# Recurrent-group norm weights applied on GpSimd during attention, and the last gate-projection units reordered around the pool change

A Trainium2 kernel in Tile, reviewed for correctness before it was run.

## The reference

~~~python
import jax, jax.numpy as jnp
from jax import lax
import numpy as np
D_MODEL = 2048
BATCH = 1
SEQ = 512
DEPTH = 1
N_HEADS = 8
N_KV_HEADS = 2
HEAD_DIM = 128
ATTN_WIDTH = N_HEADS * HEAD_DIM
KV_WIDTH = N_KV_HEADS * HEAD_DIM
Q_BLOCK = 128
ROPE_THETA = 10000.0
ROPE_PAIRS = HEAD_DIM // 4
GRID_W = 64
LRU_WIDTH = D_MODEL // 2
LRU_BLOCKS = 8
LRU_BW = LRU_WIDTH // LRU_BLOCKS
LRU_C = 8.0
CONV_W = 4
CONV_PAD = (2, 1)
MIX_WIDTH = ATTN_WIDTH + LRU_WIDTH
IN_WIDTH = ATTN_WIDTH + 2 * KV_WIDTH + ATTN_WIDTH + 2 * LRU_WIDTH
SPLITS = (ATTN_WIDTH,
          ATTN_WIDTH + KV_WIDTH,
          ATTN_WIDTH + 2 * KV_WIDTH,
          2 * ATTN_WIDTH + 2 * KV_WIDTH,
          2 * ATTN_WIDTH + 2 * KV_WIDTH + LRU_WIDTH)
EPS = 1e-6
kernel_name = "hymba_griffin_axialrope_hybrid_block"
def rms_norm(x, w):
    xf = x.astype(jnp.float32)
    y = xf * lax.rsqrt(jnp.mean(xf * xf, axis=-1, keepdims=True) + EPS)
    return (y * w.astype(jnp.float32)).astype(x.dtype)
def axial_rope_tables(seq_len):
    rows = seq_len // GRID_W
    row = jnp.repeat(jnp.arange(rows, dtype=jnp.float32), GRID_W)
    col = jnp.tile(jnp.arange(GRID_W, dtype=jnp.float32), rows)
    inv_freq = ROPE_THETA ** (-jnp.arange(ROPE_PAIRS, dtype=jnp.float32) / ROPE_PAIRS)
    ang_r = row[:, None] * inv_freq[None, :]
    ang_c = col[:, None] * inv_freq[None, :]
    return jnp.cos(ang_r), jnp.sin(ang_r), jnp.cos(ang_c), jnp.sin(ang_c)
def rope_half(x, cos, sin):
    c = cos[None, :, None, :]
    s = sin[None, :, None, :]
    x1, x2 = jnp.split(x, 2, axis=-1)
    return jnp.concatenate([x1 * c - x2 * s, x2 * c + x1 * s], axis=-1)
def apply_axial_rope(x, tables):
    cr, sr, cc, sc = tables
    xf = x.astype(jnp.float32)
    x_row, x_col = jnp.split(xf, 2, axis=-1)
    out = jnp.concatenate([rope_half(x_row, cr, sr), rope_half(x_col, cc, sc)], axis=-1)
    return out.astype(x.dtype)
def attention_group(q, k, v, q_norm_w, k_norm_w):
    B, S, _ = q.shape
    G = N_HEADS // N_KV_HEADS
    tables = axial_rope_tables(S)
    q = rms_norm(q.reshape(B, S, N_HEADS, HEAD_DIM), q_norm_w)
    k = rms_norm(k.reshape(B, S, N_KV_HEADS, HEAD_DIM), k_norm_w)
    q = apply_axial_rope(q, tables)
    k = apply_axial_rope(k, tables)
    v = v.reshape(B, S, N_KV_HEADS, HEAD_DIM)
    scale = HEAD_DIM ** -0.5
    nb = S // Q_BLOCK
    q_blocks = q.reshape(B, nb, Q_BLOCK, N_KV_HEADS, G, HEAD_DIM).transpose(1, 0, 3, 4, 2, 5)
    k_t = k.transpose(0, 2, 1, 3)
    v_t = v.transpose(0, 2, 1, 3)
    def block(qb):
        s = jnp.einsum('bkgqd,bksd->bkgqs', qb.astype(jnp.float32), k_t.astype(jnp.float32)) * scale
        p = jax.nn.softmax(s, axis=-1)
        return jnp.einsum('bkgqs,bksd->bkgqd', p, v_t.astype(jnp.float32)).astype(q.dtype)
    out = lax.map(block, q_blocks)
    return out.transpose(1, 0, 4, 2, 3, 5).reshape(B, S, ATTN_WIDTH)
def block_diag(x, w):
    B, S, _ = x.shape
    xb = x.reshape(B, S, LRU_BLOCKS, LRU_BW)
    return jnp.einsum('bsnc,ncd->bsnd', xb, w).reshape(B, S, LRU_WIDTH)
def linear_scan(a, b, reverse):
    def op(c1, c2):
        a1, b1 = c1
        a2, b2 = c2
        return a1 * a2, a2 * b1 + b2
    _, h = lax.associative_scan(op, (a, b), axis=1, reverse=reverse)
    return h
def rg_lru_direction(xf, wa, ba, wx, bx, lam, reverse):
    r = jax.nn.sigmoid(block_diag(xf, wa) + ba)
    i = jax.nn.sigmoid(block_diag(xf, wx) + bx)
    log_a = -LRU_C * r * jax.nn.softplus(-lam)
    a = jnp.exp(log_a)
    mult = jnp.sqrt(-jnp.expm1(2.0 * log_a))
    return linear_scan(a, mult * (i * xf), reverse)
def lru_group(xr, conv_w, conv_b, lru_wa, lru_ba, lru_wx, lru_bx, lru_lambda):
    xc = lax.conv_general_dilated(xr, conv_w.astype(xr.dtype), window_strides=(1,),
                                  padding=[CONV_PAD],
                                  dimension_numbers=('NWC', 'WIO', 'NWC'),
                                  feature_group_count=LRU_WIDTH) + conv_b
    xf = xc.astype(jnp.float32)
    h_fwd = rg_lru_direction(xf, lru_wa[0].astype(jnp.float32), lru_ba[0].astype(jnp.float32),
                             lru_wx[0].astype(jnp.float32), lru_bx[0].astype(jnp.float32),
                             lru_lambda[0].astype(jnp.float32), reverse=False)
    h_bwd = rg_lru_direction(xf, lru_wa[1].astype(jnp.float32), lru_ba[1].astype(jnp.float32),
                             lru_wx[1].astype(jnp.float32), lru_bx[1].astype(jnp.float32),
                             lru_lambda[1].astype(jnp.float32), reverse=True)
    return (h_fwd + h_bwd).astype(xr.dtype)
def setup_inputs(seed: int = 0) -> dict:
    key = jax.random.key(seed)
    ks = jax.random.split(key, 16)
    f32 = jnp.float32
    x = jax.random.normal(ks[0], (BATCH, SEQ, D_MODEL), f32)
    norm_w = 1.0 + 0.02 * jax.random.normal(ks[1], (D_MODEL,), f32)
    w_in = jax.random.normal(ks[2], (D_MODEL, IN_WIDTH), f32) * D_MODEL ** -0.5
    q_norm_w = 1.0 + 0.02 * jax.random.normal(ks[3], (HEAD_DIM,), f32)
    k_norm_w = 1.0 + 0.02 * jax.random.normal(ks[4], (HEAD_DIM,), f32)
    conv_w = jax.random.normal(ks[5], (CONV_W, 1, LRU_WIDTH), f32) * CONV_W ** -0.5
    conv_b = 0.01 * jax.random.normal(ks[6], (LRU_WIDTH,), f32)
    lru_wa = jax.random.normal(ks[7], (2, LRU_BLOCKS, LRU_BW, LRU_BW), f32) * LRU_BW ** -0.5
    lru_ba = 0.01 * jax.random.normal(ks[8], (2, LRU_WIDTH), f32)
    lru_wx = jax.random.normal(ks[9], (2, LRU_BLOCKS, LRU_BW, LRU_BW), f32) * LRU_BW ** -0.5
    lru_bx = 0.01 * jax.random.normal(ks[10], (2, LRU_WIDTH), f32)
    u = jax.random.uniform(ks[11], (2, LRU_WIDTH), f32, minval=0.9, maxval=0.999)
    a0 = u ** (1.0 / LRU_C)
    lru_lambda = jnp.log(a0) - jnp.log1p(-a0)
    attn_norm_w = 1.0 + 0.02 * jax.random.normal(ks[12], (ATTN_WIDTH,), f32)
    lru_norm_w = 1.0 + 0.02 * jax.random.normal(ks[13], (LRU_WIDTH,), f32)
    w_out = jax.random.normal(ks[14], (MIX_WIDTH, D_MODEL), f32) * MIX_WIDTH ** -0.5
    return {"x": x, "norm_w": norm_w, "w_in": w_in, "q_norm_w": q_norm_w, "k_norm_w": k_norm_w,
            "conv_w": conv_w, "conv_b": conv_b, "lru_wa": lru_wa, "lru_ba": lru_ba,
            "lru_wx": lru_wx, "lru_bx": lru_bx, "lru_lambda": lru_lambda,
            "attn_norm_w": attn_norm_w, "lru_norm_w": lru_norm_w, "w_out": w_out}
def hybrid_layer(x, norm_w, w_in, q_norm_w, k_norm_w, conv_w, conv_b, lru_wa, lru_ba, lru_wx,
                 lru_bx, lru_lambda, attn_norm_w, lru_norm_w, w_out):
    h = rms_norm(x, norm_w)
    proj = jnp.einsum('bsd,de->bse', h, w_in)
    q, k, v, g_attn, xr, g_lru = jnp.split(proj, SPLITS, axis=-1)
    attn_out = attention_group(q, k, v, q_norm_w, k_norm_w)
    lru_out = lru_group(xr, conv_w, conv_b, lru_wa, lru_ba, lru_wx, lru_bx, lru_lambda)
    mixed = jnp.concatenate([rms_norm(attn_out, attn_norm_w) * jax.nn.silu(g_attn),
                             rms_norm(lru_out, lru_norm_w) * jax.nn.silu(g_lru)], axis=-1)
    return x + jnp.einsum('bse,ed->bsd', mixed, w_out)
def reference(x, norm_w, w_in, q_norm_w, k_norm_w, conv_w, conv_b, lru_wa, lru_ba, lru_wx,
              lru_bx, lru_lambda, attn_norm_w, lru_norm_w, w_out):
    for _ in range(DEPTH):
        x = hybrid_layer(x, norm_w, w_in, q_norm_w, k_norm_w, conv_w, conv_b, lru_wa, lru_ba,
                         lru_wx, lru_bx, lru_lambda, attn_norm_w, lru_norm_w, w_out)
    return x
_drawn_inputs = setup_inputs
def setup_inputs(seed=0):
    import zlib
    import numpy as np
    out = dict(_drawn_inputs(seed))
    spreads = {}
    factors = {'norm_w': 3.044,
     'q_norm_w': 7.885,
     'k_norm_w': 7.817,
     'lru_ba': 54.462,
     'lru_bx': 42.226,
     'attn_norm_w': 31.492,
     'lru_norm_w': 29.702,
     'conv_b': 3.218}
    for name, (base, spread) in spreads.items():
        noise = np.random.default_rng([zlib.crc32(name.encode()), seed]).standard_normal(out[name].shape)
        drawn = base * np.exp(spread * noise) if base else spread * noise
        out[name] = __import__('jax').numpy.asarray(drawn.astype(out[name].dtype))
    for name, factor in factors.items():
        out[name] = (out[name] * factor).astype(out[name].dtype)
    return out
~~~

## The kernel before

This version passed the check below.

Parts that the change does not touch are left out, as marked.

~~~python
import contextlib
import itertools
from contextlib import ExitStack
import numpy as np
import concourse.bass as bass
import concourse.tile as tile
from concourse import mybir
from concourse._compat import with_exitstack
from concourse.masks import make_identity
F32 = mybir.dt.float32
F32R = mybir.dt.float32r
AF = mybir.ActivationFunctionType
ALU = mybir.AluOpType
AX = mybir.AxisListType
P = 128
SEQ = 512
DM = 2048
KT = DM // P
NT = SEQ // P
HD = 128
NH = 8
NKV = 2
G = NH // NKV
NB = 8
EPS = 1e-6
GRID_W = 64
ROPE_PAIRS = HD // 4
ROPE_THETA = 10000.0
LRU_K2, LRU_B4 = 12, 9
ATT_K2, ATT_B4, ATT_PT = 7, 3, 2
AHEAD = 600
WARM, WARM2 = 10, 4
STEPS = 1, 3
SOON, FIRST = 40, 300
H = 256
NEAR = 8
C_Q, C_K, C_GA, C_XR, C_GL = 0, 1024, 1536, 2560, 3584
SLOTS = {C_XR: (7,), C_XR + SEQ: (0, 1, 2, 3, 6, 7), C_K: range(8), C_Q: (3, 4)}
R_CW, R_CB, R_BA, R_BX, R_LAM, R_AN, R_LN, R_END = 0, 32, 40, 56, 72, 88, 96, 104
# ... lines 40 to 60 left out
):
# ... lines 62 to 65 left out
    def opened(name, side):
        pools[name] = tc.alloc_tile_pool(name=name, bufs=1, side=side, reuse_waits="tile")
# ... lines 68 to 78 left out
    opened("end", "right").tile([P, 120], F32, tag="end", name="end")
# ... lines 80 to 82 left out
    ps = ctx.enter_context(tc.tile_pool(name="ps", bufs=4, space=bass.MemoryType.PSUM))
    dp = ctx.enter_context(tc.tile_pool(name="dp", bufs=1, space=bass.MemoryType.DRAM))
# ... lines 85 to 88 left out
    def x2():
        return pools["xw"].tile([P, SEQ], F32R, tag="x2", bufs=32, name=nm("x2"))
    def work():
        return ("lru", LRU_K2, LRU_B4) if "lru" in pools else ("att", ATT_K2, ATT_B4)
    def k2(dt=F32, shape=(P, SEQ)):
        pool, n, _ = work()
        return pools[pool].tile(list(shape), dt, tag="k2", bufs=n, name=nm("k2"))
    def b4(dt=F32, shape=(P, 2, SEQ)):
        pool, _, n = work()
        return pools[pool].tile(list(shape), dt, tag="b4", bufs=n, name=nm("b4"))
    def ev():
        for pool, n in (("lru", 4), ("qkv", 6), ("fin", 4)):
            if pool in pools:
                return pools[pool].tile([P, SEQ], F32, tag="ev", bufs=n, name=nm("ev"))
    def pj():
        return ps.tile([P, SEQ], F32, tag="pj", name=nm("pj"))
    def mm():
        return ps.tile([P, SEQ], F32, tag="mm", name=nm("mm"))
    def const(shape, name, dt=F32):
        return cp.tile(list(shape), dt, tag=name, name=name)
# ... lines 109 to 139 left out
    def columns(dst, src):
# ... lines 141 to 143 left out
        with tc.high_priority():
            nc.vector.tensor_copy(dst, pt[:, :n])
    def v1(r):
        return vec[:, r : r + 1]
    def in_rows(c, cols):
# ... lines 149 to 152 left out
    def wraw_first(w, r0, c0, queue):
        raw = pools["wr"].tile([P, 2, SEQ], F32, tag="wr", bufs=3, name=nm("wr"))
# ... lines 155 to 159 left out
    def wsplit(raw, k, rounded=nc.scalar.copy, parts=1):
        turn_of[0] += k
        pool = pools["wx" if "wx" in pools and turn_of[0] % 2 else "xw"]
        hi = pool.tile([P, SEQ], F32R, tag="wh", bufs=4, name=nm("wh"))
        lo = pool.tile([P, SEQ], F32R, tag="wl", bufs=4, name=nm("wl"))
# ... lines 165 to 171 left out
    def wraw(c, c0):
        raw = pools["wr"].tile([P, 2, SEQ], F32, tag="wr", bufs=3, name=nm("wr"))
# ... lines 174 to 181 left out
    SQ = NEAR // 2 + 1
# ... lines 183 to 252 left out
    def rows(dst, col):
# ... lines 254 to 256 left out
        line = dp.tile([1, SEQ], F32, tag=nm("line"), bufs=1, name=nm("line"))
# ... lines 258 to 322 left out
    def proj_tok(c0, acc):
        acc += [pj() for _ in range(NT)]
        for c in range(KT // 2):
            ws = wload(c, c0)
            paced(ws, c0, c)
            for t in range(NT):
# ... lines 329 to 332 left out
                yield c, t
    def weave(fill, chain):
        for n in chain:
            for _ in range(n):
                next(fill, None)
    def drain(fill):
        for _ in fill:
            pass
# ... lines 341 to 351 left out
    def lru_consts():
# ... lines 353 to 355 left out
        g.tensor_tensor(s, s, y, op=ALU.mult)
        g.tensor_tensor(s2, s, s, op=ALU.mult)
        both(acc, s2, 1.0 / 17, 1.0 / 15, op0=ALU.mult, op1=ALU.add)
        for j in (13, 11, 9, 7, 5, 3, 1):
            g.tensor_tensor(acc, acc, s2, op=ALU.mult)
            both(acc, acc, 1.0 / j, 0.0, op0=ALU.add, op1=ALU.add)
        g.tensor_tensor(acc, acc, s, op=ALU.mult)
        both(acc, acc, 2.0, 0.0, op0=ALU.mult, op1=ALU.add)
        both(a, lam, -1.0, 0.0, op0=ALU.mult, op1=ALU.max)
        g.tensor_tensor(a, acc, a, op=ALU.add)
        both(c1, a, -8.0, 0.0, op0=ALU.mult, op1=ALU.add)
        both(c2, a, -4.0, 0.0, op0=ALU.mult, op1=ALU.add)
    hp, ap_ = [None] * (NB // 2), [None] * (NH // 2)
    sums = {}
    def evac_bc(acc):
        res = []
        with tc.high_priority():
            for a in acc:
                e = ev()
# ... lines 375 to 378 left out
    def gate_loads(half):
        for n in range(4 * half, 4 * half + 4):
            gr = k2(shape=(P, 4, P))
            with tc.high_priority(AHEAD):
                nc.sync.dma_start(gr[:, 0:2, :], lru_wa[:, n].rearrange("d c e -> c d e"))
                nc.sync.dma_start(gr[:, 2:4, :], lru_wx[:, n].rearrange("d c e -> c d e"))
# ... lines 385 to 393 left out
    def lru_pair(n0, xrs, grs, steps, rest, bank):
        xcs, cs, rs, is_, ths = [], [], [], [], []
        for n, xr, gr in zip((n0, n0 + 1), xrs, grs):
            with tc.high_priority(AHEAD // 2):
                gh, gl = k2(F32R, (P, 4, P)), k2(F32R, (P, 4, P))
                with tc.issue_after(sigmoid[0]) if n0 == 4 else contextlib.nullcontext():
                    nc.scalar.copy(gh, gr)
                nc.vector.tensor_sub(gl, gr, f(gh))
                xc = k2()
                xcs.append(xc)
                nc.scalar.activation(
                    xc, xr, AF.Identity, bias=v1(R_CB + n), scale=v1(R_CW + 2 * NB + n)
                )
                for j, o in ((0, -2), (1, -1), (3, 1)):
                    d0, d1 = max(0, -o), SEQ - max(0, o)
                    nc.vector.scalar_tensor_tensor(
                        xc[:, d0:d1], xr[:, d0 + o : d1 + o], v1(R_CW + j * NB + n),
                        xc[:, d0:d1], op0=ALU.mult, op1=ALU.add,
                    )
                ch, cl = k2(F32R), k2(F32R)
# ... lines 414 to 416 left out
        for b, n in enumerate((n0, n0 + 1)):
# ... lines 418 to 421 left out
            for dst, j0, bias in ((rs[b], 0, R_BA), (is_[b], 2, R_BX)):
                for d in range(2):
                    pg = bank()
                    mm3(pg, gh[:, j0 + d, :], gl[:, j0 + d, :], ch, cl, True, True)
                    sigmoid[0] = nc.scalar.activation(
                        dst[:, d, :], pg, AF.Sigmoid, bias=v1(bias + d * NB + n)
                    ).ins
            i = is_[b]
            nc.vector.tensor_mul(i, i, xcs[b][:, None, :].broadcast_to([P, 2, SEQ]))
        yield rest
        for b, n in enumerate((n0, n0 + 1)):
            ths.append(b4())
            for d in range(2):
                j = d * NB + n
                nc.scalar.activation(
                    ths[b][:, d, :], rs[b][:, d, :], AF.Tanh, scale=c2[:, j : j + 1]
                )
        for b, n in enumerate((n0, n0 + 1)):
            for d in range(2):
                j, r = d * NB + n, rs[b][:, d, :]
                last = nc.scalar.activation(r, r, AF.Exp, scale=c1[:, j : j + 1])
        with tc.issue_after(last.ins):
            for t in ths:
                nc.scalar.activation(t, t, AF.Sqrt, scale=-1.0)
        for b, n in enumerate((n0, n0 + 1)):
            a, i, t = rs[b], is_[b], ths[b]
            nc.vector.scalar_tensor_tensor(t, a, 1.0, t, op0=ALU.add, op1=ALU.mult)
            nc.vector.tensor_mul(i, i, t)
            for d in range(2):
                s = slice(None, None, -1 if d else 1)
                nc.vector.tensor_tensor_scan(
                    i[:, d, s], a[:, d, s], i[:, d, s], 0.0, ALU.mult, ALU.add
                )
            if b == 0:
                hp[n // 2] = hring.tile([P, 2, SEQ], F32, name=nm("hs"))
            hsum_of[n] = nc.vector.tensor_add(hp[n // 2][:, b, :], i[:, 0, :], i[:, 1, :]).ins
    def lru_squares():
        hsum, sq = (aring.tile([P, 2, SEQ], F32, name=nm(t)) for t in ("hsum", "hsq"))
        nc.scalar.activation(hsum, hp[0], AF.Square)
        for pair in hp[1:]:
            yield 2
            nc.scalar.activation(sq, pair, AF.Square)
# ... lines 464 to 466 left out
    def rope_loads():
        wbs = pools["hi"].tile([P, 2, 2, HD], F32, tag="qh", bufs=3, name=nm("wb"))
        tabs = [pools["rope"].tile([P, NT, 2, HD], F32, name=n, tag=n) for n in ("rk", "rq")]
# ... lines 470 to 473 left out
    def rope_consts(wbs, tabs):
        for n, dst in enumerate(tabs):
            wb = wbs[:, n]
            if n:
                nc.vector.tensor_scalar(wb[:, 0, :], wb[:, 0, :], HD**-0.5, None, op0=ALU.mult)
            nc.vector.tensor_copy(
                wb[:, 1, :].rearrange("p (a s d) -> p a s d", s=2, d=32),
# ... lines 481 to 484 left out
    def evac_tok(acc, tile_of):
        res = []
        with tc.high_priority():
            for t in range(NT):
                e = tile_of()
                nc.scalar.activation(e, acc[t], AF.Identity, scale=rstd[:, t : t + 1])
                res.append(e)
        return res
    def norm_rope(es, nh, tab, rs, scaled):
        es = [e[:, : nh * HD].rearrange("p (h d) -> p h d", d=HD) for e in es]
        for e, r in zip(es, rs):
            for h in range(nh):
                sq = pools["rot"].tile([P, HD], F32, tag="sh", bufs=1, name=nm("sh"))
# ... lines 498 to 525 left out
    def kv(es):
# ... lines 527 to 529 left out
        for t in range(NT):
            vv = es[t][:, NKV * HD :]
            vt = pools["qkv"].tile([P, 2, NKV * HD], F32R, tag="v", bufs=NT, name=nm("v"))
# ... lines 533 to 536 left out
        for h in range(NKV):
            yield (11, 4)[h]
            kt = pools["qkv"].tile([P, 2, SEQ], F32R, tag="kt", bufs=NKV, name=nm("kt"))
            kth[h], ktl[h] = kt[:, 0, :], kt[:, 1, :]
            split_ps(turn(rot, h), kth[h], ktl[h])
        r_lru.append(group_rstd(sums["l"], "r_l", NB * P))
    def heads_turned(es):
        if not rots:
            y = pools["rope"].tile([P, 4, G, SEQ // 4], F32, tag="kv", name=nm("qy"))
        else:
            y = aring.tile([P, 4, G, SEQ // 4], F32, name=nm("qy"))
        q = pools["qkv"].tile([P, 4, G, P], F32R, tag="qt", bufs=2, name=nm("qt"))
        for t, e in enumerate(es):
# ... lines 550 to 552 left out
            )
        return q, moved(y, [q[:, i] for i in range(4)], (nc.gpsimd,) if rots else (nc.gpsimd, nc.sync))
    def by_squares(n):
        d = dp.tile([P, NT, G], F32, tag=nm("qd"), bufs=1, name=nm("qd"))
        nc.gpsimd.dma_start(d, q_r[n])
        for t in range(NT):
            nc.gpsimd.dma_start(
                q_p[n][32 * t : 32 * (t + 1)], d.rearrange("(j c) t h -> t c j h", c=32)[t]
            )
# ... lines 562 to 569 left out
    def turned(rot, h, by=SOON):
        hi, lo = pools["hi"].tile([P, SEQ], F32R, tag="qh", bufs=3, name=nm("qh")), rot[:, :, h]
        hi = hi.rearrange("p (i t) -> p i t", t=P)
        with tc.high_priority(by):
            nc.scalar.copy(hi, f(lo))
            nc.vector.tensor_sub(lo, f(lo), f(hi))
# ... lines 576 to 581 left out
    def soon(what, *given, by=SOON):
        with tc.high_priority(by):
            return what(*given)
    last_exp = [None]
    def softmax(sc, r):
        mx = pools["att"].tile([P, 1], F32, tag="mx", bufs=8, name=nm("mx"))
        nc.vector.tensor_reduce(mx, sc, axis=AX.X, op=ALU.max, negate=True)
        nc.scalar.activation(mx, mx, AF.Identity, scale=r)
        p = k2()
        sm = pools["att"].tile([P, 1], F32, tag="sm", bufs=8, name=nm("sm"))
        last_exp[0] = nc.scalar.activation(p, sc, AF.Exp, bias=mx, scale=r, accum_out=sm).ins
        nc.vector.reciprocal(sm, sm)
        nc.gpsimd.tensor_scalar(p, p, sm, 0.0, op0=ALU.mult, op1=ALU.add)
        return p
    def turn_weights(p, t, pth, ptl):
# ... lines 597 to 603 left out
    def values(h, pth, ptl):
# ... lines 605 to 608 left out
        if h % 2 == 0:
            ap_[h // 2] = aring.tile([P, 2, SEQ], F32, name=nm("av"))
# ... lines 611 to 614 left out
        else:
            sq = k2()
            nc.scalar.activation(sq, av, AF.Square)
            nc.gpsimd.tensor_add(asum, asum, sq)
    def turned_weights():
        return [
            pools["low"].tile([P, NT, SEQ], F32R, tag="pt", bufs=ATT_PT, name=nm("pt"))
            for _ in range(2)
        ]
    def d_tiles():
        return [
            pools["att"].tile([P, 2, H], F32R, tag=t, bufs=2, name=nm(t)) for t in ("dh", "dl")
        ]
    def attention(rots):
        pts, ps_ = {0: turned_weights()}, {}
        (q0, _), (q1, moves) = rots
        qs = first_heads
        head_at = {2 * k - 3 + (k == G): k for k in range(3, NH)}
        qs[2] = turned(q0, 2, 0)
        yield 4
        for d in range(2 * NH + 3):
            h, half = divmod(d - 4, 2)
            if h >= 0 and half == 0:
                values(h, *pts.pop(h))
            h, half = divmod(d - 2, 2)
            if 0 <= h < NH:
                if half == 0:
                    pts[h] = pts.get(h) or turned_weights()
                for t in (2 * half, 2 * half + 1):
                    turn_weights(ps_.pop((h, t)), t, *pts[h])
            h, half = divmod(d, 2)
            if h < NH:
                turn = head_at.get(d)
                if turn:
                    if d > 1:
                        yield 1
                    with tc.issue_after(last_exp[0]):
                        qs[turn] = turned((q0, q1)[turn // G], turn % G)
                for e, t in enumerate((2 * half, 2 * half + 1)):
                    r = q_p[h // G][:, t, h % G : h % G + 1]
                    ps_[h, t] = weights(qs[h], h // G, t, r, SOON if d else FIRST)
                    drain(itertools.islice(moves, 4 if d > 1 else 0))
                    yield STEPS[e] - (e == 1 and d > 1 and turn is not None)
            elif d < 2 * NH + 2:
                yield 2
            else:
                yield 0
    def gate(gs, pairs, row, sig):
        for e, g in enumerate(gs):
            if e == 0 or sig is not k2:
                ss = [sig() for _ in gs] if sig is k2 else [sig()]
                for s, src in zip(ss, gs if sig is k2 else [g]):
                    nc.scalar.activation(s, src, AF.Silu)
            s = ss[e] if sig is k2 else ss[0]
            yield 4
            dst = pairs[e // 2][:, e % 2, :]
            nc.vector.scalar_tensor_tensor(
                dst, dst, v1(row + e), s, op0=ALU.mult, op1=ALU.mult
            )
    def fin_s(shape=(P, SEQ)):
        return pools["fin"].tile(list(shape), F32, tag="s", bufs=2, name=nm("s"))
    def group_rstd(src, name, n):
        pr = mm()
        for t in range(NT):
            for k, part in enumerate(src):
                nc.tensor.matmul(
                    pr[:, t : t + 1], part[:, t * P : (t + 1) * P], ones[:, 0:1],
                    start=k == 0, stop=k == len(src) - 1,
                )
        r = const([P, NT], name)
        nc.vector.tensor_copy(r, pr[:, :NT])
# ... lines 686 to 692 left out
    def combine(src, op):
        res = pools["fin"].tile([P, 4, H], F32, tag="t4", bufs=2, name=nm("t4"))
        a = nc.vector.tensor_tensor
        if op == ALU.add:
            a(res[:, 0:2], src[:, 1:3], src[:, 0:1].broadcast_to([P, 2, H]), op=op)
            a(res[:, 2], res[:, 0], src[:, 2], op=op)
# ... lines 699 to 712 left out
    def kept(pool, n=7):
        return [pool.tile([P, n, H], F32R, tag=t, bufs=1, name=t) for t in (nm("mh"), nm("ml"))]
    mixed = [[(NH + 2 * q) * P, None] for q in range(4)] + [[2 * q * P, None] for q in range(4)]
    NW, WF = 7, 3
    wn = [0]
    def operand(src):
# ... lines 719 to 721 left out
        hi, lo = (
            pool.tile([P, SEQ], F32R, tag=f"{t}{i}", bufs=1, name=nm(t)) for t in ("oh", "ol")
# ... lines 724 to 727 left out
    def load(src):
        tag, n = ("rw", 10) if "out" in pools else ("wr", 3)
        pool = pools["out" if "out" in pools else "wr"]
        raw = pool.tile([P, SEQ], F32, tag=tag, bufs=n, name=nm(tag))
        nc.sync.dma_start(raw, src)
        return raw
    def blk(i, k, j):
        r0 = mixed[i][0] + k * P
        return w_out[r0 : r0 + P, j * SEQ : (j + 1) * SEQ]
    TA, TB, TC, TD = range(4)
    tsum = [
        [dp.tile([P, 2, SEQ], F32, tag=f"ts{c}{k}", bufs=1, name=nm("ts")) for k in range(4)]
        for c in range(4)
    ]
    gsum = [
        [dp.tile([P, 2, SEQ], F32, tag=f"gs{c}{k}", bufs=1, name=nm("gs")) for k in range(4)]
        for c in range(4)
    ]
    dsum = [dp.tile([P, 4, 2, H], F32, tag=f"ds{c}", bufs=1, name=nm("ds")) for c in range(4)]
# ... lines 747 to 756 left out
    SUMS = (
# ... lines 758 to 760 left out
    def sums_in_dram(sum_, two):
        for step in SUMS.split():
            if step != "--":
                c, t = int(step[2]), "ABCD".index(step[1])
                if step[0] == "a":
                    src = two(c, *((0, 0), (0, 0), (1, 0), (1, 1))[t])
                    nc.gpsimd.dma_start(sum_[c][t], src, accum_op=ALU.add)
                else:
                    src = (two(c, 0, 1), two(c, 1, 0), sum_[c][TA], sum_[c][TC])[t]
                    nc.gpsimd.dma_start(sum_[c][t], src)
            yield
    def x_sums(i):
        z = pools["xs"].tile([P, 2, SEQ], F32, tag="z", bufs=1, name=nm("z"))
# ... lines 774 to 781 left out
    def out_loads(g, second, i):
        add = nc.vector.tensor_add
        if g == 0:
            t = [tsum[i // 2][k][:, i % 2, :] for k in range(4)]
            for src in (
                (blk(i, 1, 1), blk(i, 1, 0), t[TD]) if second else (blk(i, 0, 1), t[TC], t[TA], t[TB])
            ):
                yield load(src)
        elif not second:
            b12, b11, b21 = load(blk(i, 0, 3)), load(blk(i, 0, 2)), load(blk(i, 1, 2))
            yield b12
            add(b12, b12, b11)
            kept_c[i] = aring.tile([P, SEQ], F32, name=nm("tc"))
            add(kept_c[i], b12, b21)
            add(b11, b11, b21)
            yield kept_c[i]
            yield b12
            yield b11
        else:
            b22, b21 = load(blk(i, 1, 3)), load(blk(i, 1, 2))
            yield b22
            add(kept_c[i], kept_c[i], b22)
            yield b21
            yield kept_c[i]
    kept_c = {}
    PASS = (((0, "P1"), (5, "Q6"), (4, "Q5"), (3, "Q7")), ((2, "P2"), (6, "Q3"), (1, "Q4")))
    TAIL, PIECES, LAST_USE = 2, 13, 22
    def uses():
        for g in range(2):
            for second in range(2):
                ops = len(PASS[second])
                for i in range(8 - TAIL):
                    for k in range(ops):
                        yield g, second, k, i
                for k in range(ops):
                    for i in range(8 - TAIL, 8):
                        yield g, second, k, i
    order_ = list(uses())
    ready, src_of, todo_ = {}, {}, [0]
    def prepare(upto):
        while todo_[0] < min(upto, len(order_)):
            g, second, k, i = use = order_[todo_[0]]
            todo_[0] += 1
            if (g, second, i) not in src_of:
                src_of[g, second, i] = out_loads(g, second, i)
            ready[use] = operand(next(src_of[g, second, i]))
    def residual(g):
        for t in range(NT):
            nc.sync.dma_start(xts[g][t], xf[t * P : (t + 1) * P, 2 * g * SEQ : 2 * (g + 1) * SEQ])
    def residual_tiles():
        return [
            pools["out"].tile([P, 2 * SEQ], F32, tag="xt", bufs=NT, name=nm("xt")) for _ in range(NT)
        ]
    def store(g, t, j, part=slice(0, SEQ), queue=None):
        cs = slice(j * SEQ + part.start, j * SEQ + part.stop)
        os_ = slice(2 * g * SEQ + cs.start, 2 * g * SEQ + cs.stop)
        (queue or nc.gpsimd).dma_start(of[t * P : (t + 1) * P, os_], xts[g][t][:, cs])
    xts = {}
    def outputs(work):
# ... lines 841 to 848 left out
        def fin_ev():
            return pools["fin"].tile([P, SEQ], F32, tag="ev", bufs=4, name=nm("ev"))
        def done(g, name, s, half=None):
# ... lines 852 to 878 left out
            else:
                hs = slice(half * H, (half + 1) * H)
                v.tensor_add(b01[:, hs], bank[name, s, half][:, :H], b01[:, hs])
                store(g, s, 1, hs, (nc.sync, nc.scalar)[half])
        def mult(use, s, half=None):
            g, second, k, i = use
            a, name = PASS[second][k]
            ah, al = mixed[i][1]
            bh, bl = ready[use]
# ... lines 888 to 901 left out
        for n, use in enumerate(order_):
            g, second, k, i = use
            prepare(n + NW - 1)
            if (second, k, i) == (0, 0, 3):
                xts.setdefault(g, None)
                xts[g] = xts[g] or residual_tiles()
                residual(g)
            if second and k and held:
                b10, c = held.pop(0)
                nc.vector.tensor_add(b10, b10, c)
            if n * PIECES // LAST_USE != (n - 1) * PIECES // LAST_USE:
                next(work, None)
            for s in range(2):
                last = g == 1 and PASS[second][k][1] == "Q4" and s == 1
                for half in (0, 1) if last else (None,):
                    for m in range(8 - TAIL, 8) if i == 7 else (i,) if i < 8 - TAIL else ():
                        if half and m == 0:
                            kept_back.append((g, second, k, m))
                        else:
                            mult((g, second, k, m), s, half)
            if k == 0 and kept_back:
                mult(kept_back.pop(), 1, 1)
    ctx.enter_context(tc.manual_schedule(engines={mybir.EngineType.PE}))
    a1, a2, a3, a4, a5 = [], [], [], [], []
# ... lines 926 to 940 left out
    given = {}
    with tc.high_priority():
        queues = nc.sync, nc.sync
        xs, ws = xload(0, queues), wraw_first(w_in, 0, C_XR, nc.sync)
        nc.scalar.dma_start(nw_st, norm_w[: NEAR * P].rearrange("(k p) -> k p", p=P))
        nc.gpsimd.dma_start(nw_far, norm_w[NEAR * P :].rearrange("(m p q) -> p m q", p=P, q=4))
        xc, raw = next(xs), next(ws)
        next(xs), next(ws)
        table = const([P, 1], "table")
        nc.scalar.activation(table, ones[:, :1], AF.Exp)
        columns(nw, nw_st)
        rest = list(xturn(xc, 0, 2))
        first = [wsplit(raw, 0, nc.vector.tensor_copy, 2)]
        for r in rest:
            r()
# ... lines 956 to 958 left out
    def split(c):
        raw = raws.pop(c)
        given[c] = [wsplit(raw, k) for k in range(2)]
    def near_load(c):
        (near[c],) = xload(c)
# ... lines 964 to 970 left out
    def maps_load(n):
        gate_maps.setdefault(0, []).extend(itertools.islice(maps, n))
    at_step = {
        (0, 2): ((near_turn, 1),),
# ... lines 975 to 986 left out
        (4, 1): ((far_square, 2), (far_square, 3)),
        (4, 2): ((xfar_turn, 6, (0,)), (next, stats, None), (xfar_turn, 6, (1,)), (raw_load, 7)),
        (5, 0): ((split, 6), (xfar_split, 6), (next, stats, None)),
        (5, 2): ((xfar_turn, 7, (0,)), (next, stats, None), (xfar_turn, 7, (1,))),
        (5, 3): ((columns, vec, vec_st), (maps_load, 2)),
        (6, 0): ((split, 7), (xfar_split, 7), (maps_load, 2)),
        (6, 1): ((next, stats, None),),
        (6, 2): ((lru_first,), (raw_load, 8)),
        (7, 0): ((split, 8),),
    }
    for step in proj_feat(C_XR, a1, first, given):
        with tc.high_priority():
            if step is None:
                first.append(wsplit(raw, 1))
                turned_x(xc, 1)
                near_load(1)
# ... lines 1003 to 1011 left out
    s1.close()
    fill = proj_feat(C_XR + SEQ, a2, given={0: given[8]}, bank=mm)
    weave(fill, lru_half(0, xrs))
    drain(fill)
    with tc.issue_after(weight_load[0]):
        wbs, (rk, rq) = rope_loads()
    kvs = []
    def kv_proj():
        yield from proj_tok(C_K, a3)
        kvs.extend(
            evac_tok(
                a3, lambda t4=pools["rope"].tile([P, NT, SEQ], F32, tag="kv", name=nm("kv")),
                i=itertools.count(): t4[:, next(i)],
            )
        )
    weave(kv_proj(), lru_half(1, evac_bc(a2)))
    with tc.issue_after(hsum_of[5]):
        rope_consts(wbs, (rk, rq))
    closed("lru")
# ... lines 1031 to 1033 left out
    ds_ = [aring.tile([P, 4, H], F32, name=nm("d")) for _ in range(2)]
    rots, first_heads = [], {}
    def q_proj(c0, acc):
# ... lines 1037 to 1041 left out
        if n == 0:
            drain(rots[0][1])
    def both():
        for n, _ in enumerate(q_proj(C_Q, a4)):
# ... lines 1046 to 1048 left out
        for n, _ in enumerate(q_proj(C_Q + SEQ, a5)):
# ... lines 1050 to 1053 left out
            yield
    fill = both()
    weave(fill, kv(kvs))
    drain(fill)
    s3.close()
    closed("rot", "rope", "wx", "xs")
    sums["a"] = pools["qkv"].tile([P, SEQ], F32, tag="asum", name="asum")
# ... lines 1061 to 1063 left out
    draws = [aring.tile([P, 2, H], F32, name=nm("draw")) for _ in range(2)]
    PRODUCTS = (
# ... lines 1066 to 1068 left out
    def product_done(name, banks):
        v, t = nc.vector, halves_of
        with tc.high_priority():
            for s, bank in enumerate(banks):
# ... lines 1073 to 1080 left out
                elif name == "Q5":
                    if s == 0:
                        wide = pools["qkv"].tile([P, 4, SEQ], F32, tag="qt", bufs=2, name=nm("qt"))
# ... lines 1084 to 1092 left out
    def gl_units(banks):
        nd = 0
        for name, left, right in PRODUCTS:
            for c in range(4):
                with tc.high_priority(AHEAD):
                    raw = pools["wr"].tile([P, 2, SEQ], F32, tag="wr", bufs=3, name=nm("wr"))
                    nc.sync.dma_start(
                        raw, gsum[c][right] if isinstance(right, int) else two_gl(c, *right)
                    )
                    if isinstance(left, int):
                        draw = draws[nd % 2]
                        nd += 1
                        nc.sync.dma_start(draw, dsum[c][:, left])
                        dh, dl = d_tiles()
                        nc.scalar.copy(dh, draw)
                        nc.vector.tensor_sub(dl, draw, f(dh))
                    ws = [wsplit(raw, n) for n in range(2)]
                for n, (wh, wl) in enumerate(ws):
                    i = 2 * c + n
                    for s, bank in enumerate(banks):
                        if isinstance(left, int):
                            lh, ll = (t[:, n, s * P : (s + 1) * P] for t in (dh, dl))
                        else:
                            k, t = left
                            ts_ = slice(t * H + s * P, t * H + (s + 1) * P)
                            lh, ll = xh[2 * i + k][:, ts_], xl[2 * i + k][:, ts_]
                        mm3(bank, lh, ll, wh, wl, i == 0, i == KT // 2 - 1)
                    if i == KT // 2 - 1:
                        product_done(name, banks)
                    yield name if i == KT // 2 - 1 else None
    def ga_units(part, res, banks):
        for c in range(KT // 2):
            with tc.high_priority(AHEAD):
                raw = pools["wr"].tile([P, 2, SEQ], F32, tag="wr", bufs=3, name=nm("wr"))
                nc.sync.dma_start(
                    raw[:, :, :H], in_rows(c, slice(C_GA + part * H, C_GA + (part + 1) * H))
                )
                wh, wl = (
                    pools["xw"].tile([P, SEQ], F32R, tag=t, bufs=4, name=nm(t)) for t in ("wh", "wl")
                )
                wh, wl = (t.rearrange("p (k e) -> p k e", k=2) for t in (wh, wl))
                nc.scalar.copy(wh, raw[:, :, :H])
                nc.vector.tensor_sub(wl, raw[:, :, :H], f(wh))
            for e, bank in enumerate(banks):
                es = slice(e * P, (e + 1) * P)
                for k in range(2):
                    kk = 2 * c + k
                    mm3(
                        bank, wh[:, k, es], wl[:, k, es], xh[kk], xl[kk], kk == 0, kk == KT - 1
                    )
                if c == KT // 2 - 1 and e == 1:
                    res.extend(evac_bc(banks))
                yield None
    def lru_gates(j):
        tiles = [halves_of[n, s] for n in (("c", "d"), ("b", "a"))[j] for s in range(2)]
        for t, tile_ in enumerate(tiles):
            with tc.issue_after(last_exp[0]):
                nc.scalar.activation(tile_, tile_, AF.Silu, scale=rstd[:, t : t + 1])
        yield
        for t, tile_ in enumerate(tiles):
            nc.scalar.activation(tile_, tile_, AF.Identity, scale=r_lru[0][:, t : t + 1])
        for m in range(4):
            h = hp[2 * j + m // 2][:, m % 2, :]
            nc.scalar.activation(h, h, AF.Identity, scale=v1(R_LN + 4 * j + m))
        yield
        if j:
            y = pools["low"].tile([P, 4, 4, P], F32, tag="pt", bufs=ATT_PT, name=nm("gy"))
        else:
            y = pools["qkv"].tile([P, 4, 4, P], F32, tag="qt", bufs=2, name=nm("gy"))
        for t, tile_ in enumerate(tiles):
            nc.vector.transpose(
                y.rearrange("p j m (t c) -> p t j m c", t=NT)[:, t],
                tile_.rearrange("p (m j r) -> p j m r", m=4, r=32),
            )
        yield
        moves = moved(y, tiles, (nc.gpsimd,))
        for _ in range(2):
            drain(itertools.islice(moves, 8))
            yield
        for h in range(2):
            pair = hp[2 * j + h].rearrange("p m (t i r) -> p i m t r", t=NT, r=32)
            for i, tile_ in enumerate(tiles):
                nc.vector.tensor_mul(
                    pair[:, i], pair[:, i],
                    tile_[:, h * H : (h + 1) * H].rearrange("p (m t r) -> p m t r", m=2, r=32),
                )
            yield
    def heads_gates(res):
        for g in res:
            with tc.issue_after(last_exp[0]):
                nc.scalar.activation(g, g, AF.Silu)
        yield
        for e, g in enumerate(res):
            dst = ap_[0][:, e, :]
            nc.vector.scalar_tensor_tensor(
                dst, dst, v1(R_AN + e), g, op0=ALU.mult, op1=ALU.mult
            )
            yield
    GATED = 70
    PLAN = "GGuuuuG" "uuuuG" "uuuuG" "uuuuG" "uuuuG" "uuuuG" "uuuu" "HHHHHHHH"
    def gates():
        early, b = [], [pj() for _ in range(4)]
        units = {"u": gl_units(b[:2]), "G": ga_units(0, early, b[2:]), "H": ga_units(1, late, b[2:])}
        todo = iter(())
        for n, unit in enumerate(itertools.chain.from_iterable((u, u) for u in PLAN)):
            done = next(units[unit])
            if 20 <= n < 72 and (n - 20) * 4 % 7 < 4:
                next(out_sums, None)
            if n == GATED:
                todo = itertools.chain(
                    lru_gates(0), itertools.islice(second, 3), heads_gates(early)
                )
            next(todo, None)
            yield
    second, fill = lru_gates(1), gates()
    with tc.manual_schedule(engines={mybir.EngineType.Pool}):
        weave(fill, attention(rots))
        for _ in range(8):
            next(fill)
        r = group_rstd([sums["a"]], "r_a", NH * HD)
        for _ in range(3):
            next(fill)
        row = rows(gbc, r)
        drain(second)
    closed("low", "att", "qkv", "hi")
    opened("fin", "right")
    with tc.issue_after(row):
        drain(out_sums)
    def build(i, pair, where):
        mixed[i][1] = hi, lo = where(7)
        return seven(pair, ALU.subtract, hi, lo)
    for q in range(4):
        for _ in range(2):
            next(fill, None)
        drain(build(q, hp[q], lambda n: kept(pools["fin"])))
    drain(fill)
    def later():
        for pair in ap_[:2]:
            normed(pair)
        yield 6
        todo = gate(late, ap_[1:2], R_AN + 2, fin_s)
        yield next(todo)
        drain(
            build(4, ap_[0], lambda n: [hring.tile([P, n, H], F32R, name=nm(t)) for t in ("mh", "ml")])
        )
        yield from todo
        for pair in ap_[2:]:
            normed(pair)
    acc = []
    fill = proj_feat(C_GA + SEQ, acc)
    weave(fill, later())
    drain(fill)
    gs = evac_bc(acc)
    with tc.high_priority(AHEAD):
        prepare(2)
    closed("xw", "wr")
    opened("out", "left")
    last_mixed = [kept(pools["out"]) for _ in range(3)]
    with tc.high_priority(AHEAD):
        prepare(NW - 1)
    xts[0] = residual_tiles()
    def last_gates():
        yield from build(5, ap_[1], lambda n: last_mixed[0])
        for i in (6, 7):
            for e in range(2):
# ... lines 1258 to 1260 left out
                nc.vector.scalar_tensor_tensor(
                    dst, dst, v1(R_AN + 4 + k), sg, op0=ALU.mult, op1=ALU.mult
                )
                yield
            yield from build(i, ap_[i - 4], lambda n: last_mixed[i - 5])
    with tc.manual_schedule(
        engines={mybir.EngineType.Activation, mybir.EngineType.DVE, mybir.EngineType.SP}
    ):
# ... lines 1269 to 1281 left out
_INS = [
# ... lines 1283 to 1285 left out
def kernel(**inputs):
# ... lines 1287 to 1291 left out
    for name, a in given + [("rope", _rope_table())]:
        arrays[f"in_{name}_dram"] = a
        args.append(
            nc.dram_tensor(
# ... lines 1296 to 1298 left out
    args.append(nc.dram_tensor("out_0_dram", (1, SEQ, DM), F32, kind="ExternalOutput").ap())
    with tile.TileContext(nc) as tc:
        hybrid_kernel(tc, *args)
    r = _run(nc, [arrays], core_ids=[0])
    return r.results[0]["out_0_dram"]
~~~

## The change

The eight multiplications of the recurrent output by `lru_norm_w` leave ScalarE, where `lru_gates` ran them in a crowded stretch, and run on GpSimd, one per attention step from d = 2 to 9. The rest of the second attention-gate projection is issued before the last recurrent gate products. Those products are queued behind the projection's last weight split on VectorE, so TensorE is fed first and VectorE does the gating afterwards. The four `build` calls then run without projection units woven between them.

~~~diff
--- before.py
+++ after.py
@@ -654,8 +654,11 @@
                     r = q_p[h // G][:, t, h % G : h % G + 1]
                     ps_[h, t] = weights(qs[h], h // G, t, r, SOON if d else FIRST)
                     drain(itertools.islice(moves, 4 if d > 1 else 0))
                     yield STEPS[e] - (e == 1 and d > 1 and turn is not None)
+                if 2 <= d < 2 + NB:
+                    hs = hp[(d - 2) // 2][:, d % 2, :]
+                    nc.gpsimd.tensor_scalar(hs, hs, v1(R_LN + d - 2), 0.0, op0=ALU.mult, op1=ALU.add)
             elif d < 2 * NH + 2:
                 yield 2
             else:
                 yield 0
@@ -1119,8 +1122,9 @@
                         mm3(bank, lh, ll, wh, wl, i == 0, i == KT // 2 - 1)
                     if i == KT // 2 - 1:
                         product_done(name, banks)
                     yield name if i == KT // 2 - 1 else None
+    last_split = [None]
     def ga_units(part, res, banks):
         for c in range(KT // 2):
             with tc.high_priority(AHEAD):
                 raw = pools["wr"].tile([P, 2, SEQ], F32, tag="wr", bufs=3, name=nm("wr"))
@@ -1131,9 +1135,9 @@
                     pools["xw"].tile([P, SEQ], F32R, tag=t, bufs=4, name=nm(t)) for t in ("wh", "wl")
                 )
                 wh, wl = (t.rearrange("p (k e) -> p k e", k=2) for t in (wh, wl))
                 nc.scalar.copy(wh, raw[:, :, :H])
-                nc.vector.tensor_sub(wl, raw[:, :, :H], f(wh))
+                last_split[0] = nc.vector.tensor_sub(wl, raw[:, :, :H], f(wh)).ins
             for e, bank in enumerate(banks):
                 es = slice(e * P, (e + 1) * P)
                 for k in range(2):
                     kk = 2 * c + k
@@ -1150,11 +1154,8 @@
                 nc.scalar.activation(tile_, tile_, AF.Silu, scale=rstd[:, t : t + 1])
         yield
         for t, tile_ in enumerate(tiles):
             nc.scalar.activation(tile_, tile_, AF.Identity, scale=r_lru[0][:, t : t + 1])
-        for m in range(4):
-            h = hp[2 * j + m // 2][:, m % 2, :]
-            nc.scalar.activation(h, h, AF.Identity, scale=v1(R_LN + 4 * j + m))
         yield
         if j:
             y = pools["low"].tile([P, 4, 4, P], F32, tag="pt", bufs=ATT_PT, name=nm("gy"))
         else:
@@ -1212,21 +1213,23 @@
         r = group_rstd([sums["a"]], "r_a", NH * HD)
         for _ in range(3):
             next(fill)
         row = rows(gbc, r)
-        drain(second)
+        for _ in range(2):
+            next(second)
+        drain(itertools.islice(fill, 7))
+        with tc.issue_after(last_split[0]):
+            drain(second)
     closed("low", "att", "qkv", "hi")
     opened("fin", "right")
     with tc.issue_after(row):
         drain(out_sums)
     def build(i, pair, where):
         mixed[i][1] = hi, lo = where(7)
         return seven(pair, ALU.subtract, hi, lo)
+    drain(fill)
     for q in range(4):
-        for _ in range(2):
-            next(fill, None)
         drain(build(q, hp[q], lambda n: kept(pools["fin"])))
-    drain(fill)
     def later():
         for pair in ap_[:2]:
             normed(pair)
         yield 6
~~~

## The check

The check is the build for the chip, then a run in the instruction-level simulator with its race detector on. The run must end, and the outputs must be finite and agree with the reference within bounds. The ways it can end:

A. it passes
B. a data race: two accesses to the same memory (SBUF, PSUM or DRAM) that nothing orders, a PSUM bank conflict among them
C. a semaphore race: a wait that different increments can meet, or an increment or clear that is not ordered with a wait and can change what the wait sees
D. deadlock or hang: instructions wait on each other for ever, whether the build finds the cycle, the simulator stops, or the run times out
E. NaN or inf turns up in an output or on the way
F. wrong values: finite, but they differ from the reference by more than the check allows
G. a read of memory that was never written or still holds another tile's data, or an access out of bounds
H. the build refuses the kernel: no space, an operand or instruction that the hardware rules do not allow, or a check of the builder such as low-precision accumulation
I. the chip stops the program with an error

## The review, before the run

**Moved scaling: indices.** The old code scaled `hp[2 * j + m // 2][:, m % 2, :]` by `R_LN + 4 * j + m`. With n = d - 2, the new code scales `hp[n // 2][:, n % 2]` by `R_LN + n`, for n = 0..7. `d % 2` equals `(d - 2) % 2`, and all eight values lie inside the `h < NH` branch. Coverage is exact and happens once.

**Moved scaling: order.** The squares of `hp` must see unscaled data. `kv` ends with `r_lru.append(group_rstd(sums["l"], ...))`, and `weave(fill, kv(kvs))` runs it to its end before attention, so Tile sees the squares as earlier readers. The gate products are traced after d = 9 (n >= 75). All of these are tracked tile accesses.

**Moved scaling: operand and engine rules.** The form matches the existing `nc.gpsimd.tensor_scalar(p, p, sm, 0.0, ...)`: fp32, SBUF, a `[P, 1]` scalar, and no PSUM operand. Pool is in written order there, but each new instruction waits only for older work.

**Numerics.** One fp32 multiply plus zero replaces Identity with a scale. This is safe.

**Generator `second`.** GATED = 70. `lru_gates(0)` takes n = 70..76, `islice(second, 3)` takes 77..79, and `heads_gates` takes 80..82. The two new `next(second)` calls therefore reach the two move steps, and only the multiplies remain for the last drain. No StopIteration arises.

**`issue_after(last_split[0])`.** This is a VectorE ordering edge to the last H split. That split depends on DMA, the `wl` slots and earlier matmuls, never on the recurrent products. There is no cycle.

**PE order and PSUM.** The H matmuls that moved still follow `group_rstd` and precede `proj_feat(C_GA + SEQ)`. Banks `b[2:]` are unchanged.

**The count of `fill`.** `PLAN` has 7 + 25 + 4 + 8 = 44 letters, so `gates` has 88 steps.
- Attention yields 4, then 16 × 4, then 2 + 2 + 0, which is 72.
- `range(8)` and `range(3)` bring the total to 83.
- Five steps remain, n = 83..87.
- `drain(itertools.islice(fill, 7))` therefore exhausts the generator, and the later `drain(fill)` does nothing.

The step n = 87 is the sixteenth H step, where `res.extend(evac_bc(banks))` fills `late`. `evac_bc` calls `ev()`, which takes the first open pool among `lru`, `qkv` and `fin`.
- Before the change, this step ran inside the `for q` loop at q = 2, after `opened("fin", "right")`, so `late` came from `fin`.
- Now it runs before `closed("low", "att", "qkv", "hi")`, so both `late` tiles are allocated in `qkv`.
- `qkv` is then closed and `fin` is opened on the right side.
- Much later, `gate(late, ap_[1:2], R_AN + 2, fin_s)` still reads those tiles.

This is a read through a pool already given back. The visible code otherwise avoids that: the second `heads_turned` keeps `y` in `aring`, because its moves outlive `rope`. Keeping a final `drain(fill)` suggests that one unit was meant to remain, but 7 is larger than 5.

What follows depends on Tile:
- A check on tiles of a closed pool would refuse the kernel while it is traced.
- If reuse waits on whole pools, Silu of `late` into a `fin` tile waits for `fin`, `fin` waits for `qkv`, and `qkv` waits for that Silu. That is a cycle.
- If releases wait for every accessor and `reuse_waits="tile"` acts per tile, overlapping `kept` or `t4` tiles merely wait for the Silu. The kernel can then pass unless the `s` slot itself overlaps `late`.
- If release ignores late readers, `fin` data overwrites `late`.

No visible line closes this. Slot pressure in `qkv` looks fine: `early` frees up two of six `ev` slots.

Least trusted place: `drain(itertools.islice(fill, 7))` ahead of `closed(...)`.

A 0.33, B 0.06, C 0.005, D 0.19, E 0.01, F 0.035, G 0.11, H 0.255, I 0.005. Passing has the largest single share, but the failures together outweigh it, and a builder refusal leads among them.

Forecast: H

## The result

The version deadlocked.

~~~text
DeadlockException: Deadlock detected!
Tile mh_993_4735 (needed by I-4741, InstTensorCopy from kernel.py::713) is waiting for a slot of tag 'hring_71_4' of pool 'hq' (bufs=1); live tiles on the bytes of that tag's free slots: hs_197_909, hs_237_1121.
If tiles on the same bytes must be live at the same time, give one of them other bytes, for example with offset= or a larger ring window.
  line 1303, in kernel: with tile.TileContext(nc) as tc:
~~~

## The repair

A later version passed the same check. Against the failing version:

~~~diff
--- before.py
+++ after.py
@@ -1210,19 +1210,19 @@
         weave(fill, attention(rots))
         for _ in range(8):
             next(fill)
         r = group_rstd([sums["a"]], "r_a", NH * HD)
         for _ in range(3):
             next(fill)
         row = rows(gbc, r)
         for _ in range(2):
             next(second)
-        drain(itertools.islice(fill, 7))
+        drain(itertools.islice(fill, 4))
         with tc.issue_after(last_split[0]):
             drain(second)
     closed("low", "att", "qkv", "hi")
     opened("fin", "right")
     with tc.issue_after(row):
         drain(out_sums)
     def build(i, pair, where):
         mixed[i][1] = hi, lo = where(7)
         return seven(pair, ALU.subtract, hi, lo)
~~~

## Why

**What changed place.** The fault is `drain(itertools.islice(fill, 7))` standing before `closed("low", "att", "qkv", "hi")`. `PLAN` has 44 letters, so `gates()` has 88 steps. Attention takes 4 + 64 + 4 = 72, then `range(8)` and `range(3)` bring the count to 83. Five steps are left, n = 83 to 87, so a slice of 7 takes them all and the later `drain(fill)` finds nothing.

Step n = 87 is the sixteenth H step. It runs `res.extend(evac_bc(banks))`, which fills `late` with two tiles from `ev()`. `ev()` takes the first open pool of `lru`, `qkv`, `fin`. Before the change this step ran in the `for q` loop at q = 2, when `fin` was open and `qkv` closed. In the failing version `qkv` is still open, so `late` lives there.

**Code order of waiter and holder.**
1. `late` is written (n = 87).
2. `qkv` is closed and `fin` is opened.
3. `build` for q = 0 to 3 reads `hp[0]` to `hp[3]` and writes `kept(pools["fin"])` tiles.
4. In `later()`, `yield next(todo)` traces the Silu of `late[0]`.
5. `build(4, ap_[0], ...)` takes `mh` and `ml` from `hring`.
6. `yield from todo` traces the Silu of `late[1]`.

The holders named, `hs_197_909` and `hs_237_1121`, are `hs` tiles of `lru_pair`, far earlier in code than the waiter `mh_993_4735`. The only `mh` taken from `hring` in the printed code is that of `build(4, ...)`. It needs 7 × 256 × 4 = 7168 bytes per partition and an `hs` tile has 4096, so it spans two of them. By ring order these are `hp[0]` and `hp[1]` (inferred).

Their last readers in code are `build(0, ...)` and `build(1, ...)`. So the `mh` of step 5 waits for the builds of step 3, which precede it. That wait is harmless unless those builds are stuck.

They write `fin` tiles. The eight `kept` tiles alone take 57344 bytes per partition, and each has its own tag with `bufs=1`, so none can choose another slot. A `fin` tile lying on bytes of a `late` tile must wait until the Silu that reads that tile (step 4 or step 6) has run. Those reads come later in code and write `s` tiles that are themselves in `fin`.

**The repair.** With 4, steps n = 83 to 86 run before the close, and n = 87 runs in `drain(fill)` after `opened("fin", "right")`. `late` then comes from `fin` again. The split of the last H block is traced at n = 86, so `last_split[0]` names the same instruction in both versions.

The edge `tc.issue_after(last_split[0])`, the GpSimd scaling and the unwoven builds all stay in the passing version, so none of them alone causes the deadlock. The repair removes the tiles that outlived their pool; it does not silence a check.

**Not settled.** The message shows one waiter and its two holders, not the whole cycle. The byte layout of `qkv` and `fin` is not printed. That a `fin` tile lies on `late` is inferred from the code and the repair; which one it is, and whether a Silu is held by its own `s` slot lying on `late` bytes or by something else, is not known.

## On a chip

Nothing would reach a chip: the exception is raised at `with tile.TileContext(nc) as tc:`, while the kernel is built. That it is a build-time stop rests on the tool message; what the program would do without these waits is not shown.

## The review in hindsight

The review named the cause: 83 steps taken, five left, `late` allocated in `qkv`, read after the close. It chose another letter, H, and gave D 0.19, although its own largest share was A.

What went wrong is the weight put on the branch "A check on tiles of a closed pool would refuse the kernel while it is traced." No such check was shown. `reuse_waits="tile"` and a release that depends on all accessors both point to a wait instead.

Its second branch named a cycle for waits on whole pools, and its third allowed for the `s` slot overlapping `late`, which may be what happened. It did not set out the code order. The builds of `hp[0]` to `hp[3]` fill `fin` first. The Silu of `late[1]` stands after `build(4, ...)`, and its output is also a `fin` tile. Nor did it follow the `mh` tile that `build(4, ...)` takes from `hring`, which needs bytes of two `hs` tiles that the earlier builds still read. Any `fin` tile of those builds on bytes of `late` waits for a read that comes later in code, which is a shape a slot deadlock can take.

## What to carry to other kernels

When work is moved across the close of one pool and the opening of another, check which pool each allocation helper now picks, and list every reader that comes after the close. A tile with readers after its pool is closed can make the new pool's tiles on its bytes wait for later code, and if that code itself needs tiles of the new pool, the slots can deadlock. Count a generator's remaining steps exactly: here a slice of 7 against five left moved the two `late` tiles into the wrong pool, and a slice of 4 passed.
